# A change to a kernel

A Trainium2 kernel in raw Bass. Each change is traced through the code before it is run; then its result is given, and at the end why.

## The inputs

From the reference program:

~~~python
D_MODEL = 1024
BATCH = 1
SEQ = 256
DEPTH = 2
HEAD_DIM = 64
NSA_HEADS = 8
NSA_GROUPS = 2
CMP_BLOCK = 32
CMP_STRIDE = 16
CMP_HIDDEN = 256
SEL_BLOCK = 64
SEL_TOPK = 8
NSA_WINDOW = 512
SWA_HEADS = 8
SWA_GROUPS = 2
SWA_WINDOW = 128
FOX_HEADS = 8
FOX_GATE_BIAS = 3.0
Q_BLOCK = 128
REL_BUCKETS = 32
REL_MAX_DIST = 128
D_FF = 2816
N_BRANCH = 3
LN_EPS = 1e-5
DN_ALPHA = (2 * DEPTH) ** 0.25
DN_BETA = (8 * DEPTH) ** -0.25
W_A = NSA_HEADS * HEAD_DIM
KV_A = NSA_GROUPS * HEAD_DIM
W_B = SWA_HEADS * HEAD_DIM
KV_B = SWA_GROUPS * HEAD_DIM
W_C = FOX_HEADS * HEAD_DIM
D_IN = W_A + 6 * KV_A + 3 * NSA_HEADS + W_B + 2 * KV_B + 3 * W_C + FOX_HEADS
N_MIXERS = 2
SSD_D_INNER = 2 * D_MODEL
SSD_HEAD_DIM = 64
SSD_N_HEADS = SSD_D_INNER // SSD_HEAD_DIM
SSD_N_GROUPS = 4
SSD_HEADS_PER_GROUP = SSD_N_HEADS // SSD_N_GROUPS
SSD_D_STATE = 128
SSD_D_CONV = 4
SSD_CHUNK = 128
SSD_CONV_DIM = SSD_D_INNER + 2 * SSD_N_GROUPS * SSD_D_STATE
ATT_HEAD_DIM = 64
ROPE_THETA = 500000.0
def setup_inputs(seed=0):
    out = dict(first_inputs(seed))
    for name, value in second_inputs(seed + 1).items():
        if name != "x":
            out[name + "_2"] = value
    return out
def setup_inputs(seed=0):
    import zlib
    import numpy as np
    out = dict(_drawn_inputs(seed))
    spreads = {}
    factors = {'cmp_pe_k': 28.302,
     'cmp_pe_v': 5.167,
     'swa_sinks': 7.675,
     'fox_b_f': 39.64,
     'b_gate': 51.826,
     'ssd_conv_b_2': 3.151,
     'ssd_d_2': 30.103,
     'ssd_norm_w_2': 5.033,
     'moe_b_router_group_2': 18.366,
     'moe_b_router_expert_2': 6.492}
    for name, (base, spread) in spreads.items():
        noise = np.random.default_rng([zlib.crc32(name.encode()), seed]).standard_normal(out[name].shape)
        drawn = base * np.exp(spread * noise) if base else spread * noise
        out[name] = jnp.asarray(drawn.astype(out[name].dtype))
    for name, factor in factors.items():
        out[name] = (out[name] * factor).astype(out[name].dtype)
    return out
~~~

## The kernel

This version passes the check below. Parts that the changes do not touch are left out, as marked.

~~~python
from contextlib import ExitStack
import numpy as np
import concourse.bass as bass
from concourse import mybir
F32 = mybir.dt.float32
F32R = mybir.dt.float32r
I32 = mybir.dt.int32
ALU = mybir.AluOpType
ACT = mybir.ActivationFunctionType
AX = mybir.AxisListType.X
P = 128
D = 1024
# ... lines 13 to 16 left out
HD = 64
SCALE = HD ** -0.5
NEG = -1e30
D_FF = 2816
CHUNK = 256
# ... lines 22 to 25 left out
NC_CMP = 15
# ... lines 27 to 37 left out
    def __init__(self, sem, credit=0):
        self.sem = sem
        self.base = credit
        self.issued = credit
    def one(self):
        self.issued += 1
        return 1
    def at(self, n):
        return self.base + n
class Chain:
    def __init__(self, sem):
        self.sem = sem
        self.n = 0
    def link(self, eng, ins):
        self.n += 1
        ins.then_inc(self.sem, 1)
        eng.wait_ge(self.sem, self.n)
class WeightStream:
# ... lines 56 to 63 left out
    def slot(self, pos):
        return self.ring[:, pos % RING, :]
# ... lines 66 to 84 left out
    def ready(self, pe, pos):
        pe.wait_ge(self.landed[pos % RING], self.value[pos])
def cols8(ap):
    return ap.rearrange("p (k n) -> p k n", k=8)
# ... lines 89 to 132 left out
        self.ident = sb("ident", [P, P])
# ... lines 134 to 136 left out
        self.tiny = sb("tiny", [P, 64])
        self.taken = 0
        self.etaken = 0
        self.ps = ctx.enter_context(nc.psum_tensor("ps", [P, 8, 512], F32))
# ... lines 141 to 147 left out
        self.small = self.counted("small_loads_landed")
# ... lines 149 to 182 left out
        self.aux_pe = self.counted("aux_tensor_steps")
        self.aux_act = self.counted("aux_scalar_steps")
        self.aux_dve = self.counted("aux_vector_steps")
# ... lines 186 to 208 left out
    def take(self, n):
        v = self.arena[:, self.taken:self.taken + n]
        self.taken += n
        assert self.taken <= 14600, self.taken
        return v
# ... lines 214 to 218 left out
def window(view, offset, dims):
    return bass.AP(view.tensor, view.offset + offset, [view.ap[0]] + dims)
def setup_stage(c):
    nc, a, ps = c.nc, c.a, c.ps
# ... lines 223 to 229 left out
    with nc.Block() as block:
        @block.sync
        def _(sp):
            sp.dma_start(c.x[:, :, :], a["x"][0].rearrange("(t p) n -> p t n", p=P)).then_inc(c.small.sem, 16)
            sp.dma_start(c.ident[:, :], a["c_ident"]).then_inc(c.small.sem, 16)
            sp.dma_start(rb[0:32, :], a["rel_bias"]).then_inc(c.small.sem, 16)
            sp.dma_start(onehot[0:32, :], a["c_onehot"]).then_inc(c.small.sem, 16)
            sp.dma_start(bmask[0:16, :], a["c_bmask"]).then_inc(c.small.sem, 16)
            sp.dma_start(E_v[:, 16, :], a["c_causal"]).then_inc(c.small.sem, 16)
            sp.dma_start(c.tri[:, :, :], a["c_tri"]).then_inc(c.small.sem, 16)
            sp.dma_start(c.tiny[:, 0:2], a["c_cols"]).then_inc(c.small.sem, 16)
# ... lines 241 to 246 left out
        def _(pe):
            pe.wait_ge(c.small.sem, 16 * 8)
# ... lines 249 to 255 left out
        def _(dve):
            dve.memset(c.ones[:, :], 1.0)
            dve.memset(c.zeros[:, :], 0.0)
            dve.memset(c.tiny[:, 2:3], 0.0).then_inc(s.used, RING)
            dve.memset(c.tiny[:, 3:4], 0.0).then_inc(c.h_full.sem, 4)
            dve.memset(c.tiny[:, 8:9], 0.0).then_inc(c.units_done.sem, UNITS)
            dve.memset(c.tiny[:, 4:8], 0.0).then_inc(c.setup_dve.sem, 1)
# ... lines 263 to 297 left out
def flip_bias_stage(c):
# ... lines 299 to 302 left out
    with c.nc.Block() as block:
        @block.sync
        def _(sp):
            sp.dma_start(flip, c.a["c_flip"]).then_inc(c.small.sem, 16)
        @block.tensor
        def _(pe):
            pe.wait_ge(c.bias_landed.sem, 16)
            pe.wait_ge(c.small.sem, c.small.at(16))
            for h in range(N_TILES):
# ... lines 312 to 314 left out
                pe.matmul(c.ps[:, h % 8, 0:384], flip, E_v[:, h, :], start=True, stop=True).then_inc(c.aux_pe.sem, c.aux_pe.one())
        @block.vector
        def _(dve):
            for h in range(0, N_TILES, 2):
                dve.wait_ge(c.aux_pe.sem, c.aux_pe.at(h + 1))
                dve.tensor_copy(E_v[:, h, :], c.ps[:, h % 8, 0:384]).then_inc(c.aux_dve.sem, c.aux_dve.one())
        @block.scalar
        def _(act):
            for h in range(1, N_TILES, 2):
                act.wait_ge(c.aux_pe.sem, c.aux_pe.at(h + 1))
                act.activation(E_v[:, h, :], c.ps[:, h % 8, 0:384], ACT.Copy).then_inc(c.aux_act.sem, c.aux_act.one())
# ... lines 326 to 340 left out
def mlp_programs(c, mlp, load_norm, load_first, w_parts, x_parts, h_parts, hid, sg):
    nc, ps, s = c.nc, c.ps, c.stream
# ... lines 343 to 361 left out
    with nc.Block() as block:
# ... lines 363 to 368 left out
        def _(pe):
# ... lines 370 to 373 left out
            def chunk(i, n):
                for u, (slot, half, b) in enumerate(units(n)):
                    pe.wait_ge(c.w_split.sem, i * 6 * BODY + c.w_split.at(6 * n + u + 1))
                    w = [part(b, which, slot) for which in range(2)]
                    if u < 4:
# ... lines 379 to 381 left out
                        for k in range(KT):
                            for of_w, of_x in PARTS:
                                mm = pe.matmul(ps[:, 4 + m % 4, u % 2 * S:(u % 2 + 1) * S], w[of_w][:, k, :],
                                               x_parts[of_x][:, k, :], start=(k == 0 and (of_w, of_x) == PARTS[0]),
                                               stop=(k == KT - 1 and (of_w, of_x) == PARTS[-1]))
                    else:
                        pe.wait_ge(c.h_full.sem, i * TURN + c.h_full.at(2 * n + half + 1))
                        for t in range(TT):
                            for cols in range(2):
                                for of_w, of_h in PARTS:
                                    mm = pe.matmul(ps[:, 2 * t + cols, :], h_parts[of_h][:, half, t * P:(t + 1) * P],
                                                   w[of_w][:, cols * 512:(cols + 1) * 512], start=False, stop=False)
                    mm.then_inc(c.units_done.sem, 1)
# ... lines 395 to 399 left out
        def _(act):
            load_norm(act)
            def chunk(i, n):
                for u, (slot, half, b) in enumerate(units(n)):
# ... lines 404 to 406 left out
                    act.activation(part(b, 0, slot), source(slot, half), ACT.Copy).then_inc(c.w_hi.sem, 1)
# ... lines 408 to 412 left out
            for part_k in range(4):
                k = slice(2 * part_k, 2 * part_k + 2)
                act.activation(x_parts[0][:, k, :], c.xT[:, k, :], ACT.Copy).then_inc(c.x_hi.sem, 1)
# ... lines 416 to 453 left out
def norm_stage(c, weight, last=False):
    nc, ps, s = c.nc, c.ps, c.stream
# ... lines 456 to 459 left out
    with nc.Block() as block:
# ... lines 461 to 468 left out
        def _(dve):
            ch = c.dve_chain
            for t in range(TT):
# ... lines 472 to 474 left out
                for half in range(2):
                    ins = dve.bn_stats(stats[:, t, half, :], c.x[:, t, half * 512:(half + 1) * 512])
# ... lines 477 to 479 left out
            for t in range(TT):
                dve.wait_ge(c.std.sem, c.std.at(t + 1))
                ch.link(dve, dve.reciprocal(rstd[:, t, 0:1], rstd[:, t, 1:2]))
                ch.link(dve, dve.tensor_scalar(c.x[:, t, :], c.x[:, t, :], mv[:, t, 0:1], rstd[:, t, 0:1], ALU.subtract, ALU.mult))
                if t == 0:
                    dve.wait_ge(c.norm_loaded.sem, c.norm_loaded.at(0))
                ch.link(dve, dve.tensor_tensor(c.x[:, t, :], c.x[:, t, :], c.norm[:, 0, :], ALU.mult))
                dve.tensor_tensor(c.x[:, t, :], c.x[:, t, :], c.norm[:, 1, :], ALU.add).then_inc(c.x_new.sem, c.x_new.one())
        @block.scalar
        def _(act):
# ... lines 490 to 492 left out
            if not last:
                for t in range(TT):
                    act.wait_ge(c.xT_ps.sem, c.xT_ps.at(t + 1))
                    act.activation(c.xT[:, :, t * P:(t + 1) * P],
                                   ps[:, 4 + 2 * t:6 + 2 * t, :].rearrange("p b (k n) -> p (b k) n", k=4), ACT.Copy)
        @block.tensor
        def _(pe):
            if not last:
                for t in range(TT):
                    pe.wait_ge(c.x_new.sem, c.x_new.at(t + 1))
                    for k in range(KT):
                        m = pe.transpose(ps[:, 4 + 2 * t + k // 4, (k % 4) * P:(k % 4 + 1) * P],
                                         c.x[:, t, k * P:(k + 1) * P], c.ident[:, :])
# ... lines 506 to 510 left out
    def __init__(self, products, copy, engine, needs=(), frees=0):
        self.products = products
        self.copy = copy
        self.engine = engine
        self.needs = needs
        self.frees = frees
def run_projections(c, groups, pe=None, act=None, dve=None, banks=(4, 5, 6, 7), owed=0):
# ... lines 518 to 522 left out
    for g, grp in enumerate(groups):
        bank = c.ps[:, banks[g % nb], :]
        if pe is not None:
# ... lines 526 to 528 left out
            for pos in grp.needs:
                s.ready(pe, pos)
# ... lines 531 to 550 left out
def copier(dst, src):
    def copy(eng, bank):
        if eng.engine == mybir.EngineType.Activation:
            return eng.activation(dst, src(bank), ACT.Copy)
        return eng.tensor_copy(dst, src(bank))
    return copy
def feature_tiles(c, pos, cols, dst, engine, frees=0):
# ... lines 558 to 560 left out
class Unit:
    def __init__(self, q, k, nk, bias, values, extra=None, sink=None):
# ... lines 563 to 565 left out
        self.bias = bias
# ... lines 567 to 569 left out
def attention_stage(c, units, raw, nm, lsum, before=None):
    nc, ps, s = c.nc, c.ps, c.stream
# ... lines 572 to 578 left out
    def blocks(u):
        if units[u].nk == NC_CMP:
            return [(0, 0, 0), (1, 0, P)]
        return [(0, 0, 0), (0, P, P), (1, 0, 2 * P)]
    with nc.Block() as block:
        @block.tensor
        def _(pe):
            for step in range(n + 3):
# ... lines 587 to 599 left out
                if 0 <= u < n:
# ... lines 601 to 605 left out
                    for slot, k0, col in blocks(u):
                        m = pe.transpose(ps[0:nk, 2 + u % 2, col:col + P], p[:, slot, k0:k0 + nk], c.ident[:, :])
# ... lines 608 to 622 left out
        def _(dve):
            ch = c.dve_chain
            for step in range(n + 4):
                u = step
                if u < n:
# ... lines 628 to 632 left out
                    ins = dve.scalar_tensor_tensor(sv, lay(u, ps[:, u % 2, :]), SCALE, un.bias, ALU.mult, ALU.add)
                    ins.then_inc(c.s_ready.sem, c.s_ready.one())
                    dve.wait_ge(c.s_ready.sem, c.s_ready.at(u + 1))
                    ch.link(dve, dve.tensor_reduce(mx[u % 2], sv, AX, ALU.max))
                    if un.sink is not None:
                        ins = dve.tensor_scalar(nm[:, u, :], mx[u % 2], -1.0, un.sink, ALU.mult, ALU.min)
                    else:
                        ins = dve.tensor_scalar(nm[:, u, :], mx[u % 2], -1.0, None, ALU.mult)
                    ins.then_inc(c.nm_ready.sem, c.nm_ready.one())
                u = step - 4
                if 0 <= u < n:
                    dve.wait_ge(c.o_ps.sem, c.o_ps.at(u + 1))
                    dve.tensor_copy(raw[:, u, :, :], ps[:, 4 + u % 2, 0:2 * HD].rearrange("p (s d) -> p s d", s=2)
                                    ).then_inc(c.o_raw.sem, c.o_raw.one())
        @block.scalar
        def _(act):
            for step in range(n + 2):
                u = step
                if u < n:
                    act.wait_ge(c.nm_ready.sem, c.nm_ready.at(u + 1))
                    sv = lay(u, sb_s[u % 3])
                    for slot in range(2):
                        ins = act.activation(sv[:, slot, :], sv[:, slot, :], ACT.Exp, bias=nm[:, u, slot:slot + 1],
                                             accum_out=lsum[:, u, slot:slot + 1])
                    ins.then_inc(c.p_ready.sem, c.p_ready.one())
                u = step - 2
                if 0 <= u < n:
# ... lines 660 to 664 left out
                    act.activation(sb_pT[u % 2][0:nk, 0:w], ps[0:nk, 2 + u % 2, 0:w], ACT.Copy
                                   ).then_inc(c.pt_ready.sem, c.pt_ready.one())
    c.next_stage()
def transpose_mix(c, rows, outT, n):
    def tensor(pe):
        for g in range(n // 2):
            if g >= 4:
                pe.wait_ge(c.mixT.sem, c.mixT.at(g - 3))
            for f in range(2 * g, 2 * g + 2):
                for t in range(TT):
                    m = pe.transpose(c.ps[:, 4 + g % 4, (f % 2) * S + t * P:(f % 2) * S + (t + 1) * P],
                                     rows[:, 1 - t, f * P:(f + 1) * P], c.ident[:, :])
            m.then_inc(c.mixT_ps.sem, c.mixT_ps.one())
    def scalar(act):
        for g in range(n // 2):
            act.wait_ge(c.mixT_ps.sem, c.mixT_ps.at(g + 1))
            act.activation(outT[:, 2 * g:2 * g + 2, :], c.ps[:, 4 + g % 4, :].rearrange("p (f n) -> p f n", f=2),
                           ACT.Copy).then_inc(c.mixT.sem, c.mixT.one())
    return tensor, scalar
class MixPlan:
    def __init__(self, c, l):
        s, a = c.stream, c.a
        w = a["w_in"][l]
        def pair(c0, i):
            def part(g, h):
                lo, src = (2 * h + g) * HD, c0 + 256 * g + (2 * i + h) * HD
                return (lambda v: cols8(v)[:, :, lo:lo + HD]), w[:, src:src + HD].rearrange("(k p) n -> p k n", p=P)
# ... lines 692 to 700 left out
        self.qc = [straight(2072 + CHUNK * i) for i in range(2)]
        self.kc = [straight(2584 + CHUNK * i) for i in range(2)]
        self.vc = [straight(3096 + CHUNK * i) for i in range(2)]
        self.gf = s.add(((lambda v: cols8(v)[:, :, 0:24]), w[:, 1280:1304].rearrange("(k p) n -> p k n", p=P)),
                        ((lambda v: cols8(v)[:, :, 24:32]), w[:, 3608:3616].rearrange("(k p) n -> p k n", p=P)))
        self.cw1 = [[s.add(col_piece(a[name][l][r * D:(r + 1) * D, :], 0)) for r in range(2)]
                    for name in ("cmp_k_w1", "cmp_v_w1")]
        self.cw2 = s.add(((lambda v: v[:, 0:P].rearrange("p (j n) -> p j n", j=2)), a["cmp_k_w2"][l].rearrange("(j p) n -> p j n", p=P)),
                         ((lambda v: v[:, P:2 * P].rearrange("p (j n) -> p j n", j=2)), a["cmp_v_w2"][l].rearrange("(j p) n -> p j n", p=P)))
        self.proj_end = len(s.loads)
        self.br = []
        self.gate = []
        for b, name in enumerate(("w_br_a", "w_br_b", "w_br_c")):
            self.br.append([s.add(row_piece(a[name][l], r * 2 * P)) for r in range(2)])
            self.gate.append([s.add(col_piece(a["w_gate"][l], b * D + CHUNK * i)) for i in range(4)])
        self.out = [s.add(row_piece(a["w_out"][l], r * 2 * P)) for r in range(4)]
        self.end = len(s.loads)
def mix_buffers(c):
    c.taken = 0
    b = {}
    b["qT"] = c.take(12 * S).rearrange("p (i n) -> p i n", i=12)
    b["kT"] = c.take(7 * S).rearrange("p (i n) -> p i n", i=7)
    b["v"] = c.take(3 * 2 * P).rearrange("p (v t n) -> p v t n", v=3, t=2)
    b["vc"] = c.take(2 * 512).rearrange("p (t n) -> p t n", t=2)
# ... lines 725 to 731 stand in the diff
    b["bf"] = c.take(8)
    b["sinks"] = c.take(8)
    b["bgate"] = c.take(24)
    b["lf"] = c.take(16).rearrange("p (t n) -> p t n", t=2)
    b["lt"] = c.take(32).rearrange("p (k t n) -> p k t n", k=2, t=2)
    b["cT"] = c.take(2 * S).rearrange("p (k n) -> p k n", k=2)
    b["G"] = c.take(48).rearrange("p (s n) -> p s n", s=2)
    b["nm"] = c.take(2 * N_UNITS).rearrange("p (u s) -> p u s", s=2)
    b["lsum"] = c.take(2 * N_UNITS).rearrange("p (u s) -> p u s", s=2)
    b["es"] = c.take(16).rearrange("p (u s) -> p u s", s=2)
    b["raw"] = c.take(N_UNITS * 2 * HD).rearrange("p (u s d) -> p u s d", u=N_UNITS, s=2)
    return b
def mix_projection_stage(c, plan, b, l):
    nc, s, a = c.nc, c.stream, c.a
    def pair_tiles(pos, i0, last):
        def cols(k, j):
            return cols8(s.slot(pos))[:, k, j * P:(j + 1) * P]
        return feature_tiles(c, pos, cols, b["qT"][:, i0:i0 + 2, :], "act", 1)
    def straight_tiles(pos, dst):
        return feature_tiles(c, pos, lambda k, j: cols8(s.slot(pos))[:, k, j * P:(j + 1) * P], dst, "act", 1)
    def kv_tile(pos, ik, iv):
        w = cols8(s.slot(pos))
# ... lines 754 to 759 left out
    def compress_input():
        w = cols8(s.slot(plan.cmp))
        return Group(lambda bank: [[(bank[64 * par:64 * par + 64, q * P:(q + 1) * P], w[:, k, q * HD:(q + 1) * HD],
                                     c.xT[:, k, par:S:2]) for k in range(KT)] for q in range(4) for par in range(2)],
                     copier(b["z2"], lambda bank: bank), "dve", (plan.cmp,), 1)
    def value_rows(pos, i):
        w = cols8(s.slot(pos))
        return Group(lambda bank: [[(bank[:, t * S:(t + 1) * S], c.xT[:, k, t * P:(t + 1) * P], w[:, k, :])
                                    for k in range(KT)] for t in range(TT)],
                     copier(b["vc"][:, :, i * CHUNK:(i + 1) * CHUNK], lambda bank: bank.rearrange("p (t n) -> p t n", t=2)),
                     "dve", (pos,), 1)
    wgf = cols8(s.slot(plan.gf))
# ... lines 772 to 775 left out
              + kv_tile(plan.slc, 0, 0) + kv_tile(plan.win, 1, 1)
              + [pair_tiles(plan.qb[i], 4 + 2 * i, False) for i in range(2)] + kv_tile(plan.kvb, 2, 2)
              + [straight_tiles(plan.qc[i], b["qT"][:, 8 + 2 * i:10 + 2 * i, :]) for i in range(2)]
              + [straight_tiles(plan.kc[i], b["kT"][:, 3 + 2 * i:5 + 2 * i, :]) for i in range(2)]
              + [value_rows(plan.vc[i], i) for i in range(2)] + [gf])
    with nc.Block() as block:
        @block.sync
        def _(sp):
            s.issue(sp, plan.cw1[0][0] + AHEAD)
        @block.tensor
        def _(pe):
            _, owed = run_projections(c, groups, pe=pe)
            settle(c, pe, owed)
        @block.scalar
        def _(act):
            for dst, src in ((b["pe"], a["c_pe"][l]), (b["bf"], a["fox_b_f"][l].partition_broadcast(P)),
                             (b["sinks"], a["swa_sinks"][l].partition_broadcast(P)), (b["bgate"], a["c_bgate"][l])):
                act.dma_start(dst, src).then_inc(c.small.sem, 16)
            run_projections(c, groups, act=act)
        @block.vector
        def _(dve):
            run_projections(c, groups, dve=dve)
    c.small.issued += 64
# ... lines 799 to 830 stand in the diff
            pe.wait_ge(c.aux_act.sem, c.aux_act.at(3))
            for g in range(2):
                for j in range(2):
                    pe.matmul(ps[64 * g:64 * g + 64, 7, 0:NC_CMP], w2[:, 0, j, :], hidT[:, 0, j, g * NC_CMP:(g + 1) * NC_CMP],
                              start=(j == 0), stop=(j == 1))
            for g in range(2):
                for j in range(2):
                    pe.matmul(ps[0:NC_CMP, 7, 64 + g * HD:64 + (g + 1) * HD], hidT[:, 1, j, g * NC_CMP:(g + 1) * NC_CMP],
                              w2[:, 1, j, :], start=(j == 0), stop=(j == 1))
            pe.drain().then_inc(c.aux_pe.sem, c.aux_pe.one())
            pe.drain().then_inc(s.used, 1)
# ... lines 842 to 875 stand in the diff
            dve.tensor_copy(b["kcT"], ps[:, 7, 0:NC_CMP])
            dve.tensor_copy(b["vcmp"][0:NC_CMP, :, :], ps[0:NC_CMP, 7, 64:64 + 2 * HD].rearrange("p (g n) -> p g n", g=2))
    c.next_stage()
def mix_units(c, b):
    def bias(h):
        return window(c.E[:, :], h * 384, [[P, 2], [1, S]])
    units = []
    for branch in range(3):
        for h in range(8):
            g, i = h // 4, h % 4
            lo = 64 * g
            q = (lambda t, i=i, lo=lo: b["qT"][lo:lo + 64, i, t * P:(t + 1) * P])
            if branch < 2:
                units.append(Unit(q, b["kT"][lo:lo + 64, branch, :], S, bias(h),
                                  [b["v"][:, branch, t, g * HD:(g + 1) * HD] for t in range(TT)]))
            else:
                units.append(Unit(q, b["kcT"][lo:lo + 64, :], NC_CMP, window(c.E[:, :], h * 384 + 31, [[P, 2], [16, NC_CMP]]),
                                  [b["vcmp"][0:NC_CMP, g, :]]))
    for h in range(8):
        g, i = h // 4, h % 4
        lo = 64 * g
        q = (lambda t, i=i, lo=lo: b["qT"][lo:lo + 64, 4 + i, t * P:(t + 1) * P])
        units.append(Unit(q, b["kT"][lo:lo + 64, 2, :], S, bias(8 + h),
                          [b["v"][:, 2, t, g * HD:(g + 1) * HD] for t in range(TT)], sink=b["sinks"][:, h:h + 1]))
    for h in range(8):
        i, lo = h // 2, 64 * (h % 2)
        q = (lambda t, i=i, lo=lo: b["qT"][lo:lo + 64, 8 + i, t * P:(t + 1) * P])
        extra = (lambda t, h=h: [(b["cT"][0:8, 0, t * P:(t + 1) * P], c.ident[0:8, h:h + 1].to_broadcast([8, S])),
                                 (c.ident[0:8, h:h + 1].to_broadcast([8, P]), b["cT"][0:8, 1, :])])
        units.append(Unit(q, b["kT"][lo:lo + 64, 3 + i, :], S, bias(16),
# ... lines 906 to 909 left out
def mix_combine_stage(c, b):
    nc = c.nc
    raw, nm, lsum, es, G = b["raw"], b["nm"], b["lsum"], b["es"], b["G"]
    rows = c.arena[:, 0:2 * 1536].rearrange("p (s n) -> p s n", s=2)
    outT_v = raw[:, 0:24, :, :].rearrange("p u s d -> p (u s d)").rearrange("p (f n) -> p f n", f=12)
    tensor, scalar = transpose_mix(c, rows, outT_v, 12)
    with nc.Block() as block:
        @block.vector
        def _(dve):
            ch = c.dve_chain
            dve.tensor_tensor(es, nm[:, 24:32, :], spread(b["sinks"], 2), ALU.subtract).then_inc(c.aux_dve.sem, c.aux_dve.one())
            dve.wait_ge(c.aux_act.sem, c.aux_act.at(1))
            ch.link(dve, dve.tensor_tensor(lsum[:, 24:32, :], lsum[:, 24:32, :], es, ALU.add))
            ch.link(dve, dve.tensor_scalar(lsum, lsum, 1e-30, None, ALU.max))
            ch.link(dve, dve.reciprocal(lsum, lsum))
            ch.link(dve, dve.tensor_scalar(lsum[:, 16:24, 1], lsum[:, 16:24, 1], c.tiny[:, 0:1], None, ALU.mult))
            for br, col in ((0, 1), (1, 2), (2, 0)):
                gv = bass.AP(G.tensor, G.offset + col, [G.ap[0], [3, 8], [24, 2]])
                ins = dve.tensor_tensor(lsum[:, 8 * br:8 * br + 8, :], lsum[:, 8 * br:8 * br + 8, :], gv, ALU.mult)
            ch.link(dve, ins)
            def head_rows(m):
                return rows[:, :, m * 512:(m + 1) * 512].rearrange("p s (h d) -> p h s d", h=8)
            def scaled(dst, u0):
                return dve.tensor_tensor(dst, raw[:, u0:u0 + 8, :, :], spread(lsum[:, u0:u0 + 8, :], HD), ALU.mult)
# ... lines 934 to 936 left out
            scaled(raw[:, 8:16, :, :], 8)
            ch.link(dve, scaled(raw[:, 16:24, :, :], 16))
            ch.link(dve, dve.tensor_tensor(raw[:, 8:16, :, :], raw[:, 8:16, :, :], raw[:, 16:24, :, :], ALU.add))
            dve.tensor_tensor(head_rows(0), head_rows(0), raw[:, 8:16, :, :], ALU.add).then_inc(c.mix.sem, c.mix.one())
        @block.scalar
        def _(act):
            act.wait_ge(c.aux_dve.sem, c.aux_dve.at(1))
            act.activation(es, es, ACT.Exp).then_inc(c.aux_act.sem, c.aux_act.one())
# ... lines 945 to 951 left out
def mix_merge_stage(c, plan, b, outT, load_norm):
    nc, s, ps = c.nc, c.stream, c.ps
# ... lines 954 to 956 left out
    with nc.Block() as block:
# ... lines 958 to 961 left out
        def _(pe):
            for g in range(24):
# ... lines 964 to 967 left out
                if f == 0:
                    for pos in plan.br[br]:
                        s.ready(pe, pos)
                if f % 2 == 0:
                    s.ready(pe, plan.gate[br][f // 2])
                w = cols8(s.slot(plan.gate[br][f // 2]))
# ... lines 974 to 984 left out
            for r in range(4):
                s.ready(pe, plan.out[r])
# ... lines 987 to 997 left out
        def _(act):
            load_norm(act)
            for g in range(24):
# ... lines 1001 to 1003 left out
                act.activation(sgm[g % 2], ps[:, 4 + g % 4, 0:S], ACT.Sigmoid, bias=b["bgate"][:, g:g + 1]
                               ).then_inc(c.gate_act.sem, c.gate_act.one())
        @block.vector
        def _(dve):
            ch = c.dve_chain
            for g in range(24):
# ... lines 1010 to 1014 left out
                else:
                    tmp = tmps[g % 2]
                    dve.wait_ge(c.merged.sem, c.merged.at(g - 1))
                    ch.link(dve, dve.tensor_tensor(tmp, out, sgm[g % 2], ALU.mult))
                    dve.tensor_tensor(mT[:, f, :], mT[:, f, :], tmp, ALU.add).then_inc(c.merged.sem, c.merged.one())
    c.next_stage()
def token_mix(c, plan, l, load_norm):
# ... lines 1022 to 1024 left out
    attention_stage(c, mix_units(c, b), b["raw"], b["nm"], b["lsum"])
    outT = mix_combine_stage(c, b)
    mix_merge_stage(c, plan, b, outT, load_norm)
class SsdPlan:
    def __init__(self, c):
        s, a = c.stream, c.a
        w = a["ssd_w_in_2"][0]
        self.z = [s.add(col_piece(w, CHUNK * i)) for i in range(8)]
        self.xbc = [s.add(col_piece(w, 2048 + CHUNK * i)) for i in range(12)]
# ... lines 1034 to 1037 left out
def ssd_mixer(c, plan, load_norm):
    nc, s, ps, a = c.nc, c.stream, c.ps, c.a
# ... lines 1040 to 1062 left out
    def z_group(i):
        w = cols8(s.slot(plan.z[i]))
# ... lines 1065 to 1068 left out
    with nc.Block() as block:
        @block.sync
        def _(sp):
            for dst, src in ((cols[:, 0:152], a["c_ssd"]), (dtb, a["ssd_dt_bias_2"][0].partition_broadcast(P)),
                             (alog, a["ssd_a_log_2"][0].partition_broadcast(P))):
                sp.dma_start(dst, src).then_inc(c.small.sem, 16)
            s.issue(sp, plan.proj_end + AHEAD)
        @block.tensor
        def _(pe):
            owed = 0
            for g in range(8 + 24):
# ... lines 1080 to 1086 left out
                if is_z:
                    s.ready(pe, plan.z[g])
                    w = cols8(s.slot(plan.z[g]))
                    tiles = [(ps[:, bank, j * S:(j + 1) * S], j) for j in range(2)]
                    free = 1
                else:
                    i = g - 8
                    if i % 2 == 0:
                        s.ready(pe, plan.xbc[i // 2])
                    w = cols8(s.slot(plan.xbc[i // 2]))
# ... lines 1097 to 1107 left out
            s.ready(pe, plan.dt)
            w = cols8(s.slot(plan.dt))
# ... lines 1110 to 1119 left out
        def _(act):
# ... lines 1121 to 1124 left out
            for i in range(24):
                act.wait_ge(c.by_dve.sem, c.by_dve.at(i + 1))
                act.activation(xbc[:, i, :], conv[i % 2], ACT.Silu).then_inc(c.aux_act.sem, c.aux_act.one())
        @block.vector
        def _(dve):
            ch = c.dve_chain
            dve.wait_ge(c.small.sem, c.small.at(48))
            for i in range(24):
                dve.wait_ge(c.proj_full.sem, c.proj_full.at(8 + i + 1))
                if i >= 2:
                    dve.wait_ge(c.aux_act.sem, c.aux_act.at(i - 1))
                u, y = ps[:, 4 + i % 4, 0:S], conv[i % 2]
                ch.link(dve, dve.tensor_scalar(y, u, conv_w[:, i, 3:4], conv_b[:, i:i + 1], ALU.mult, ALU.add))
                for k in (2, 1, 0):
                    d = 3 - k
                    ins = dve.scalar_tensor_tensor(y[:, d:S], u[:, 0:S - d], conv_w[:, i, k:k + 1], y[:, d:S], ALU.mult, ALU.add)
                    if k:
                        ch.link(dve, ins)
                ins.then_inc(c.by_dve.sem, c.by_dve.one())
# ... lines 1144 to 1148 left out
    with nc.Block() as block:
        @block.scalar
        def _(act):
            ch = c.act_chain
            act.wait_ge(c.aux_dve.sem, c.aux_dve.at(1))
            ch.link(act, act.activation(dt1, dt1, ACT.Exp, scale=-1.0))
            act.activation(alog, alog, ACT.Exp).then_inc(c.aux_act.sem, c.aux_act.one())
            act.activation(dt1, dt1, ACT.Ln, bias=c.ones[:, 0:1]).then_inc(c.aux_act.sem, c.aux_act.one())
        @block.vector
        def _(dve):
            ch = c.dve_chain
            dve.scalar_tensor_tensor(dt1, dt, -1.0, dt, ALU.mult, ALU.max).then_inc(c.aux_dve.sem, c.aux_dve.one())
            dve.wait_ge(c.aux_act.sem, c.aux_act.at(2))
            ch.link(dve, dve.scalar_tensor_tensor(dt, dt, 0.0, dt1, ALU.max, ALU.add))
            dve.scalar_tensor_tensor(da, dt, -1.0, bass.AP(alog.tensor, alog.offset, [alog.ap[0], [0, 2], [1, 32]]),
                                     ALU.mult, ALU.mult).then_inc(c.aux_dve.sem, c.aux_dve.one())
# ... lines 1165 to 1170 left out
            for g in range(PG):
                dve.wait_ge(c.aux_pe.sem, c.aux_pe.at(g + 1))
                dve.tensor_tensor(cb[:, g, 0:S], ps[:, 4 + g % 4, 0:S], c.tri[:, 0, :], ALU.mult)
                dve.tensor_tensor(cb[:, g, S:384], ps[:, 4 + g % 4, S:384], c.tri[:, 1, P:S], ALU.mult).then_inc(c.by_dve.sem, c.by_dve.one())
            dve.wait_ge(c.aux_pe.sem, c.aux_pe.at(5))
# ... lines 1176 to 1179 left out
        def _(pe):
# ... lines 1181 to 1187 left out
            for g in range(PG):
                pe.matmul(ps[:, 4 + g, 0:S], xbc[:, 16 + g, 0:P], xbc[:, 20 + g, :], start=True, stop=True)
                pe.matmul(ps[:, 4 + g, S:384], xbc[:, 16 + g, P:S], xbc[:, 20 + g, P:S], start=True, stop=True
                          ).then_inc(c.aux_pe.sem, c.aux_pe.one())
            pe.wait_ge(c.aux_dve.sem, c.aux_dve.at(2))
# ... lines 1193 to 1198 left out
            m.then_inc(c.aux_pe.sem, c.aux_pe.one())
    c.next_stage()
    with nc.Block() as block:
# ... lines 1202 to 1220 left out
        def _(dve):
            ch = c.dve_chain
            for step in range(NH + 3):
# ... lines 1224 to 1236 left out
                if h >= 0 and h % 2 == 1:
                    i = h // 2
                    dve.wait_ge(c.o_ps.sem, c.o_ps.at(h + 1))
                    ins = dve.scalar_tensor_tensor(xbc[:, i, :], xbc[:, i, :], dskip[:, i:i + 1], ps[:, 2 + i % 2, 0:S], ALU.mult, ALU.add)
                    ins.then_inc(c.o_raw.sem, c.o_raw.one())
# ... lines 1242 to 1251 left out
    with nc.Block() as block:
# ... lines 1253 to 1256 left out
        def _(act):
            load_norm(act)
            for i in range(16):
                act.activation(xbc[:, i, :], zT[:, i, :], ACT.Square).then_inc(c.aux_act.sem, c.aux_act.one())
# ... lines 1261 to 1264 left out
        def _(pe):
            for g in range(PG):
                for i in range(4):
                    pe.wait_ge(c.aux_act.sem, c.aux_act.at(4 * g + i + 1))
                    m = pe.matmul(ps[:, 4 + g, 0:S], c.ones[:, :], xbc[:, 4 * g + i, :], start=(i == 0), stop=(i == 3))
                m.then_inc(c.aux_pe.sem, c.aux_pe.one())
# ... lines 1271 to 1282 left out
        def _(dve):
            ch = c.dve_chain
            for g in range(PG):
                dve.wait_ge(c.aux_pe.sem, c.aux_pe.at(g + 1))
# ... lines 1287 to 1291 left out
                for i in range(4):
                    k = 4 * g + i
                    ins = dve.scalar_tensor_tensor(zT[:, k, :], zT[:, k, :], norm_w[:, k:k + 1], rstd, ALU.mult, ALU.mult)
                ins.then_inc(c.mix.sem, c.mix.one())
# ... lines 1296 to 1310 left out
def router_stage(c, plan, l):
    nc, s, ps, a = c.nc, c.stream, c.ps, c.a
# ... lines 1313 to 1320 left out
    bias = c.take(36)
# ... lines 1322 to 1331 left out
    with nc.Block() as block:
        @block.sync
        def _(sp):
            sp.dma_start(bias[:, 0:4], a["moe_b_router_group_2"][l].partition_broadcast(P)).then_inc(c.small.sem, 16)
            sp.dma_start(bias[:, 4:36], a["moe_b_router_expert_2"][l].partition_broadcast(P)).then_inc(c.small.sem, 16)
            sp.dma_start(first, a["c_first"]).then_inc(c.small.sem, 16)
            sp.dma_start(iota, a["c_iota"]).then_inc(c.small.sem, 16)
            s.issue(sp, plan.router_end + AHEAD)
            sp.wait_ge(c.aux_dve.sem, c.aux_dve.at(7))
# ... lines 1341 to 1344 left out
        def _(pe):
# ... lines 1346 to 1351 left out
            m.then_inc(c.aux_pe.sem, c.aux_pe.one())
            settle(c, pe, 1)
            pe.wait_ge(c.aux_dve.sem, c.aux_dve.at(2))
# ... lines 1355 to 1358 left out
            m.then_inc(c.aux_pe.sem, c.aux_pe.one())
            pe.wait_ge(c.aux_dve.sem, c.aux_dve.at(5))
# ... lines 1361 to 1363 left out
            pe.transpose(ps[0:1, 7, 0:P], most[:, 0:1], c.ident[:, :]).then_inc(c.aux_pe.sem, c.aux_pe.one())
        @block.scalar
        def _(act):
            act.wait_ge(c.aux_dve.sem, c.aux_dve.at(1))
            act.activation(eg, eg, ACT.Exp).then_inc(c.aux_act.sem, c.aux_act.one())
            act.wait_ge(c.aux_dve.sem, c.aux_dve.at(3))
            act.activation(sc[:, 5, :], sc[:, 5, :], ACT.Exp).then_inc(c.aux_act.sem, c.aux_act.one())
        @block.vector
        def _(dve):
# ... lines 1373 to 1381 left out
            dve.wait_ge(c.small.sem, c.small.at(64))
            dve.wait_ge(c.aux_pe.sem, c.aux_pe.at(1))
# ... lines 1384 to 1387 left out
            dve.tensor_tensor(eg, lg[:, :, 0:4], over(sc[:, 0, :], 1, 4), ALU.subtract).then_inc(c.aux_dve.sem, c.aux_dve.one())
            do(dve.tensor_scalar(og, og, 1.0, -NEG, ALU.subtract, ALU.mult))
            for t in range(TT):
                ins = dve.tensor_tensor(e32[:, t, :].rearrange("p (g n) -> p g n", g=4), lg[:, t, 4:36].rearrange("p (g n) -> p g n", g=4),
                                        spread(o1[:, t, 0:4], 8), ALU.add)
            do(ins)
            dve.wait_ge(c.aux_act.sem, c.aux_act.at(1))
# ... lines 1395 to 1399 left out
            dve.tensor_tensor(mask, o1, o2, ALU.add).then_inc(c.aux_dve.sem, c.aux_dve.one())
            dve.tensor_tensor(sc[:, 5, :], sc[:, 0, :], sc[:, 3, :], ALU.subtract).then_inc(c.aux_dve.sem, c.aux_dve.one())
            dve.wait_ge(c.aux_act.sem, c.aux_act.at(2))
# ... lines 1403 to 1406 left out
            dve.tensor_tensor(w32, o1, over(sc[:, 6, :], 1, 32), ALU.mult).then_inc(c.aux_dve.sem, c.aux_dve.one())
            dve.wait_ge(c.aux_pe.sem, c.aux_pe.at(2))
# ... lines 1409 to 1412 left out
            dve.tensor_reduce(most[:, 0:1], slots[:, :, 0:32], mybir.AxisListType.XY, ALU.max).then_inc(c.aux_dve.sem, c.aux_dve.one())
            dve.wait_ge(c.aux_pe.sem, c.aux_pe.at(3))
            do(dve.tensor_copy(gT[0:32, :], ps[0:32, 5, 0:S]))
            do(dve.tensor_reduce(most[0:1, 2:3], ps[0:1, 7, 0:P], AX, ALU.max))
            dve.tensor_copy(sT[0:32, :], ps[0:32, 5, S:2 * S]).then_inc(c.aux_dve.sem, c.aux_dve.one())
            dve.tensor_scalar(c.over[0:1, 0:1], most[0:1, 2:3], float(SLOTS), None, ALU.is_ge).then_inc(c.aux_dve.sem, c.aux_dve.one())
# ... lines 1419 to 1423 left out
def experts_stage(c, mlp, l, load_norm, slots, iota):
    nc, ps, s = c.nc, c.ps, c.stream
# ... lines 1426 to 1462 left out
    with nc.Block() as block:
# ... lines 1464 to 1569 left out
        def _(act):
# ... lines 1571 to 1574 left out
            def packed():
# ... lines 1576 to 1580 left out
                def tokens_out(count):
                    act.wait_ge(K.gathered, count)
                    act.activation(xe, ps[:, 4:6, :].rearrange("p b (k n) -> p (b k) n", k=4), ACT.Copy).then_inc(K.xe_full, 1)
                tokens_out(1)
                with act.Fori(0, TURNS) as i:
# ... lines 1586 to 1589 left out
                    act.activation(hT, ps[:, 6, :].rearrange("p (j n) -> p j n", j=4), ACT.Copy).then_inc(K.hT_full, 1)
                    tokens_out(i + 2)
                    act.wait_ge(s.used, i * RING + (p0 + RING))
                    act.activation(y[:, 512:D], ps[:, 6, :], ACT.Copy).then_inc(K.y_full[1], 1)
# ... lines 1594 to 1651 left out
def dilated_mixer(c, plan, load_norm):
    nc, s, ps, a = c.nc, c.stream, c.ps, c.a
# ... lines 1654 to 1656 left out
    raw = c.take(24 * 2 * HD).rearrange("p (u s d) -> p u s d", u=24, s=2)
# ... lines 1658 to 1690 left out
    with nc.Block() as block:
        @block.sync
        def _(sp):
            for dst, src in ((masks, a["c_dilated"]), (rotm, a["c_rot"]), (pos_i, a["positions_2"][0].partition_broadcast(P))):
                sp.dma_start(dst, src).then_inc(c.small.sem, 16)
# ... lines 1696 to 1701 left out
        def _(act):
            run_projections(c, groups, act=act)
            act.wait_ge(c.aux_dve.sem, c.aux_dve.at(2))
# ... lines 1705 to 1707 left out
        def _(dve):
            ch = c.dve_chain
            dve.wait_ge(c.small.sem, c.small.at(48))
            ch.link(dve, dve.tensor_copy(ang, pos_i))
            ch.link(dve, dve.tensor_scalar(ang, ang, c.tiny[:, 1:2], None, ALU.mult))
            for out, shift in ((sinT, 0.0), (cosT, 0.25)):
# ... lines 1714 to 1720 left out
                dve.tensor_scalar(out, red, -3.1415925, None, ALU.max).then_inc(c.aux_dve.sem, c.aux_dve.one())
    c.small.issued += 48
    c.next_stage()
    with nc.Block() as block:
        @block.tensor
        def _(pe):
            for i in range(24):
                if i >= 4:
                    pe.wait_ge(c.by_dve.sem, c.by_dve.at(i - 3))
                pe.matmul(ps[:, 4 + i % 4, 0:S], rotm, qk[:, i, :], start=True, stop=True).then_inc(c.aux_pe.sem, c.aux_pe.one())
        @block.vector
        def _(dve):
            ch = c.dve_chain
            for i in range(24):
                dve.wait_ge(c.aux_pe.sem, c.aux_pe.at(i + 1))
                ins = dve.tensor_tensor(rot[:, (i % 2) * S:(i % 2 + 1) * S], ps[:, 4 + i % 4, 0:S], sinT, ALU.mult)
                ins.then_inc(c.by_dve.sem, c.by_dve.one())
# ... lines 1738 to 1758 left out
    with nc.Block() as block:
# ... lines 1760 to 1763 left out
        def _(dve):
# ... lines 1765 to 1769 left out
            for g in range(3):
                ins = dve.tensor_tensor(w[:, g, :], top, nmv[:, g, :], ALU.subtract)
            ins.then_inc(c.aux_dve.sem, c.aux_dve.one())
            dve.wait_ge(c.aux_act.sem, c.aux_act.at(1))
# ... lines 1774 to 1777 left out
            for g in range(3):
                ins = dve.tensor_tensor(w[:, g, :], w[:, g, :], den, ALU.mult)
            do(ins)
            hr = rows.rearrange("p s (h d) -> p h s d", h=8)
            for g in range(3):
                rg = raw[:, 8 * g:8 * g + 8, :, :]
                ins = dve.tensor_tensor(hr if g == 0 else rg, rg, spread(w[:, g, :].rearrange("p (u s) -> p u s", s=2), HD), ALU.mult)
            do(ins)
            do(dve.tensor_tensor(raw[:, 8:16, :, :], raw[:, 8:16, :, :], raw[:, 16:24, :, :], ALU.add))
            dve.tensor_tensor(hr, hr, raw[:, 8:16, :, :], ALU.add).then_inc(c.mix.sem, c.mix.one())
        @block.scalar
        def _(act):
            load_norm(act)
            act.wait_ge(c.aux_dve.sem, c.aux_dve.at(1))
            act.activation(w, w, ACT.Exp).then_inc(c.aux_act.sem, c.aux_act.one())
# ... lines 1793 to 1924 left out
~~~

## The check

Each version is built for the chip and then run in the instruction-level simulator with its race detector on. The run must end, and the outputs must be finite and agree with the reference within bounds. A version can fail by a data race, a semaphore race, a deadlock, NaN or inf, wrong values, a read of memory that it has not written, or a refusal by the build. The simulator fills memory that was never written with NaN and refuses most reads of bytes that still belong to an earlier tile.

## Change 1, to the kernel above

~~~diff
--- before.py
+++ after.py
@@ -725,7 +725,7 @@
     b["z2"] = c.take(4 * P)
     b["gf"] = c.take(2 * 32).rearrange("p (t n) -> p t n", t=2)
     b["hidT"] = c.take(2 * 2 * 30).rearrange("p (v j n) -> p v j n", v=2, j=2)
-    b["hb"] = c.take(4)
+    b["hrow"] = c.take(CHUNK)
     b["kcT"] = c.take(15)
     b["vcmp"] = c.take(2 * HD).rearrange("p (g n) -> p g n", g=2)
     b["pe"] = c.take(32)
@@ -799,32 +799,33 @@
     c.next_stage()
 def mix_small_stage(c, plan, b):
     nc, s, ps = c.nc, c.stream, c.ps
-    z2, hidT = b["z2"], b["hidT"]
+    z2, hidT, hrow = b["z2"], b["hidT"], b["hrow"]
+    zc = window(b["raw"], 0, [[16 * 2 * NC_CMP, 2], [2 * NC_CMP, 16], [1, 2 * NC_CMP]])
     with nc.Block() as block:
         @block.sync
         def _(sp):
             s.issue(sp, plan.proj_end + AHEAD)
         @block.tensor
         def _(pe):
-            pe.wait_ge(c.small.sem, c.small.at(0))
-            for v in range(2):
-                for r in range(2):
-                    s.ready(pe, plan.cw1[v][r])
-                for j in range(2):
-                    def w1(m):
-                        return cols8(s.slot(plan.cw1[v][m // 8]))[:, m % 8, j * P:(j + 1) * P]
-                    for m in range(16):
-                        pe.matmul(ps[:, 4 + v, j * 32:j * 32 + 30], w1(m), window(z2, v * 2 * P + m, [[P, 2], [8, NC_CMP]]),
-                                  start=(m == 0), stop=(m == 15))
-                    for m in range(16):
-                        mm = pe.matmul(ps[:, 4 + v, j * 32 + 30:j * 32 + 31], w1(m), b["pe"][:, v * 16 + m:v * 16 + m + 1],
-                                       start=(m == 0), stop=(m == 15))
-                mm.then_inc(c.aux_pe.sem, c.aux_pe.one())
+            pe.wait_ge(c.aux_dve.sem, c.aux_dve.at(1))
+            for m in range(16):
+                for v in range(2):
+                    if m % 8 == 0:
+                        s.ready(pe, plan.cw1[v][m // 8])
+                    mm = pe.matmul(ps[64 * v:64 * v + 2 * NC_CMP, 4 + v, 0:CHUNK], zc[:, v, m, :], cols8(s.slot(plan.cw1[v][m // 8]))[:, m % 8, :],
+                                   start=(m == 0), stop=(m == 15))
+            mm.then_inc(c.aux_pe.sem, c.aux_pe.one())
             pe.wait_ge(c.aux_dve.sem, c.aux_dve.at(3))
             for t in range(TT):
                 mm = pe.matmul(ps[0:8, 6, 0:S], b["lf"][:, t, :], c.tri[:, t, :], start=(t == 0), stop=(t == 1))
                 if t == 0:
                     mm.then_inc(s.used, 4)
+            mm.then_inc(c.aux_pe.sem, c.aux_pe.one())
+            pe.wait_ge(c.aux_act.sem, c.aux_act.at(2))
+            for v in range(2):
+                r = slice(64 * v, 64 * v + 2 * NC_CMP)
+                for j in range(2):
+                    mm = pe.transpose(ps[:, 5, (2 * v + j) * 32:(2 * v + j) * 32 + 2 * NC_CMP], hrow[r, j * P:(j + 1) * P], c.ident[r, r])
             mm.then_inc(c.aux_pe.sem, c.aux_pe.one())
             s.ready(pe, plan.cw2)
             w2 = s.slot(plan.cw2).rearrange("p (v j n) -> p v j n", v=16, j=2)
@@ -842,34 +843,37 @@
         @block.scalar
         def _(act):
             ch = c.act_chain
-            act.wait_ge(c.aux_dve.sem, c.aux_dve.at(1))
+            act.wait_ge(c.aux_dve.sem, c.aux_dve.at(2))
             ch.link(act, act.activation(b["lt"][:, 1, :, :], b["lt"][:, 1, :, :], ACT.Exp, scale=-1.0))
             act.activation(b["lt"][:, 1, :, :], b["lt"][:, 1, :, :], ACT.Ln, bias=c.ones[:, 0:1]).then_inc(c.aux_act.sem, c.aux_act.one())
+            act.wait_ge(c.aux_pe.sem, c.aux_pe.at(1))
             for v in range(2):
-                act.wait_ge(c.aux_pe.sem, c.aux_pe.at(v + 1))
-                for j in range(2):
-                    ins = act.activation(b["hb"][:, 2 * v + j:2 * v + j + 1], ps[:, 4 + v, j * 32 + 30:j * 32 + 31], ACT.Copy)
-                ch.link(act, ins)
-                for j in range(2):
-                    ins = act.activation(hidT[:, v, j, :], ps[:, 4 + v, j * 32:j * 32 + 30], ACT.Gelu_apprx_tanh,
-                                         bias=b["hb"][:, 2 * v + j:2 * v + j + 1])
-                ins.then_inc(c.aux_act.sem, c.aux_act.one())
+                r = slice(64 * v, 64 * v + 2 * NC_CMP)
+                ins = act.activation(hrow[r, :], ps[r, 4 + v, 0:CHUNK], ACT.Gelu_apprx_tanh)
+            ins.then_inc(c.aux_act.sem, c.aux_act.one())
+            act.wait_ge(c.aux_pe.sem, c.aux_pe.at(3))
+            act.activation(hidT, ps[:, 5, 0:P].rearrange("p (v j n) -> p v j n", v=2, j=2)[:, :, :, 0:2 * NC_CMP],
+                           ACT.Copy).then_inc(c.aux_act.sem, c.aux_act.one())
             for t in range(TT):
                 act.activation(b["G"][:, 1 - t, :], b["gf"][:, t, 0:24], ACT.Sigmoid)
         @block.vector
         def _(dve):
             ch = c.dve_chain
             dve.wait_ge(c.small.sem, c.small.at(0))
+            for v in range(2):
+                ins = dve.tensor_tensor(window(b["raw"], v * 16 * 2 * NC_CMP, [[2 * NC_CMP, 16], [NC_CMP, 2], [1, NC_CMP]]),
+                                        window(z2, v * 2 * P, [[1, 16], [P, 2], [8, NC_CMP]]),
+                                        window(b["pe"], v * 16, [[1, 16], [0, 2], [0, NC_CMP]]), ALU.add)
+            ins.then_inc(c.aux_dve.sem, c.aux_dve.one())
             for t in range(TT):
                 ins = dve.tensor_tensor(b["lt"][:, 0, t, :], b["gf"][:, t, 24:32], b["bf"], ALU.add)
             ch.link(dve, ins)
             dve.scalar_tensor_tensor(b["lt"][:, 1, :, :], b["lt"][:, 0, :, :], -1.0, b["lt"][:, 0, :, :], ALU.mult, ALU.max).then_inc(c.aux_dve.sem, c.aux_dve.one())
             ch.link(dve, dve.tensor_scalar(b["sinks"], b["sinks"], -1.0, None, ALU.mult))
-            dve.memset(c.tiny[:, 8:9], 0.0).then_inc(c.aux_dve.sem, c.aux_dve.one())
             dve.wait_ge(c.aux_act.sem, c.aux_act.at(1))
             dve.scalar_tensor_tensor(b["lf"], b["lt"][:, 0, :, :], 0.0, b["lt"][:, 1, :, :], ALU.min, ALU.subtract
                                      ).then_inc(c.aux_dve.sem, c.aux_dve.one())
-            dve.wait_ge(c.aux_pe.sem, c.aux_pe.at(3))
+            dve.wait_ge(c.aux_pe.sem, c.aux_pe.at(2))
             for k, sign in enumerate((1.0, -1.0)):
                 dve.tensor_scalar(b["cT"][0:8, k, :], ps[0:8, 6, 0:S], sign / SCALE, None, ALU.mult)
             dve.wait_ge(c.aux_pe.sem, c.aux_pe.at(4))
~~~

### Trace

1. The diff, in order.
 - `mix_buffers`: `hb` (4 columns) becomes `hrow` (256).
 - `mix_small_stage` head: `zc`, a window on `raw` with dims [480,2],[30,16],[1,30].
 - Tensor: the `small` wait goes. A wait on `aux_dve` 1 comes in, then 32 matmuls into banks 4 and 5 with `zc` stationary and w1 moving. The cumulative-sum matmul keeps bank 6. Four transposes of `hrow` go into bank 5.
 - Scalar: `aux_dve` 2 replaces 1; Gelu goes PSUM to `hrow`; one copy goes bank 5 to `hidT`.
 - Vector: two adds of `z2` and `pe` into `zc`; the `tiny` memset goes; the `aux_pe` wait changes from 3 to 2.

2. Space: does `take` still stay under 14600? qT 3072, kT 1792, v 768, vc 1024 give 6656. z2 512, gf 64, hidT 120, hrow 256, kcT 15, vcmp 128, pe 32 give 7783. bf, sinks and bgate add 40, lf and lt 48, cT 512: 8383. G 48, nm and lsum 160, es 16: 8607. raw, for 24+8+8 = 40 units, is 5120: 13727 columns. That is 873 below the assert. Whether `attention_stage` takes arena columns in lines 572 to 578 is left out. The printed sum fits.

3. Is `raw` free to hold `zc`? `zc` covers columns 0 to 959 of 5120. The first printed writer of `raw` is the `attention_stage` copy `dve.tensor_copy(raw[:, u, :, :], ...)`, in a later block after `c.next_stage()`. The projection block writes qT, kT, v, vc, z2, gf and the four DMA targets, none inside `raw`. The reader of `zc` is PE in this same block, whose later increments close the stage.

4. Are the new values the right ones? The old moving operand was `window(z2, v*2*P + m, [[P,2],[8,15]])`. The new in0 starts at v*256 with [[1,16],[128,2],[8,15]], so at (m,g,n) it reads v*256+m+128g+8n, the same element. The last trip, v=1, m=15, g=1, n=14, reads 256+15+128+112 = 511, the last column of z2. The output address is 480v+30m+15g+n, which `zc[:, v, m, :]` reads back with column 15g+n. The `pe` operand reads column 16v+m with two zero steps, the column the old 31st matmul used. So (z+pe)·w1 equals z·w1 plus the old bias. Each operand has three free dims, as `scaled` and `head_rows` also need.

5. Who orders `pe` and `z2` for the new reader? `dve.wait_ge(c.small.sem, c.small.at(0))` stands before the adds, and the DMAs for `pe` end in `small`. z2 comes from DVE itself in the earlier block. The wait removed from PE protected only its direct read of `pe`, which is gone; `lf` reaches PE through `aux_dve` 3.

6. Semaphore counts. `aux_dve`: the second add gives 1, the `lt` scalar_tensor_tensor 2, `lf` 3. PE waits 1 and 3, ACT waits 2, and the deleted memset carried the old 2. `aux_pe`: compression 1, sums 2, transposes 3, the final drain 4. ACT waits 1 and 3; DVE waits 2 and 4. `aux_act`: Ln 1, second Gelu 2, `hidT` 3. DVE waits 1; PE waits 2 and 3. Every number meets the producer it names, each semaphore with one incrementing engine.

7. Can these waits form a cycle? DVE reaches 2 unaided; ACT does Ln and gives 1; DVE makes `lf` and gives 3. PE needs only `aux_dve` 1 for compression and 3 for sums, then `aux_act` 2. ACT gets to 2 from `aux_pe` 1, already given. ACT then waits for `aux_pe` 3, which follows. No cycle.

8. Weight slots: the order is now k r0, v r0 at m=0 and k r1, v r1 at m=8. All four must be resident before `mm.then_inc(s.used, 4)`. The old code also gave those four back only on the t=0 sum matmul, so the load demand is unchanged. `ready` tests a semaphore per slot, so asking out of load order loses nothing. The +4 sits on a matmul behind the last w1 matmul; the Trainium skill's tensor page says matmuls complete in program order.

9. PSUM accumulation: do the interleaved groups clear each other? v=0 writes bank 4, partitions 0 to 29; v=1 writes bank 5, partitions 64 to 93. The PSUM page confines a start's clearing to the bank and quadrants written, so the groups are separate. Output is 256 fp32, half a bank. The M=30 output at partition 64 is a legal column start.

10. Bank conflicts between engines: ACT reads banks 4 and 5 after `aux_pe` 1, while PE may write bank 6. PE writes bank 5 again only after `aux_act` 2, on the second Gelu; the first precedes it on a strict FIFO queue. DVE reads bank 6 after `aux_pe` 2 while PE writes bank 5. ACT reads bank 5 after `aux_pe` 3, while PE's next target is bank 7. None overlap.

11. Transposes: `hrow[r, j*P:(j+1)*P]` is [30,128] and `c.ident[r, r]` is [30,30], both starting at partition 0 or 64, with the diagonal inside the slice. Output [128,30] lands at columns 0, 32, 64, 96. ACT reads 30 of each 32, so the unwritten two are skipped, and `hidT` is filled whole with v, j, 15g+n. `hrow` partitions 30 to 63 are never read.

12. Do v=0 and v=1 use different row tiles into one bank? Yes: K=30 at rows 0 and 64, both into bank 5, all quadrants. The PSUM page warns that TensorE writes from different row tiles into one bank can collide, and nothing waits between them. Does the check see it? The unchanged fox units print evidence: q and k at `lo` = 64 and the `extra` products at `b["cT"][0:8, ...]` belong to one unit's scores, read from bank `u % 2`. The exact matmuls stand in left-out lines. That pattern is in the passing version, so a report on this ground is possible rather than expected. Column regions are disjoint and nothing accumulates, so the simulated bytes come out right.

13. Neighbours: Exp to Ln keeps its link. Gelu reads no ACT-written SBUF, so the dropped `hb` link leaves no hazard. The `sinks` link remains. No printed line still names `hb`.

14. Weighing: values, counts and ownership agree. The riskiest new access is the transpose pair into bank 5; against ACT it is closed by `pe.wait_ge(c.aux_act.sem, c.aux_act.at(2))`, with the row-tile concern left as a modest risk. The forecast is a pass.

Verdict before the run: it passes the check (chance of passing: 85 in 100).

### Result

The version failed with a data race.

~~~text
PsumBankConflict: PSUM bank conflict (core 0): PE WRITE(ps) and the earlier PE WRITE(ps) both use PSUM bank 5, partitions 0-31, and nothing orders them: the earlier instruction is PE instruction #1725 and engine PE is only synchronized with PE instructions through #1721. PSUM collision: two Tensor Engine matmuls from different row tiles (stationary operands at SBUF partitions 0 and 64, tiling mode 32x128) write the same PSUM bank quadrant (partitions 0-127 and 0-127) without ordering. The PE array runs different row tiles of one tiling mode concurrently; on trn2 this is NRT error 1004 (PSUM_COLLISION) at 4 or more fp32 columns per matmul and silently wrong sums at 1-2 columns.
Prior Instruction I-2383 :  PE Matmult out=[dt.float32@ps_set+2592:[[4096, 128], [1, 30]]] in=[dt.float32@ident_set:[[128, 30], [1, 30]], dt.float32@arena_1_set+7480:[[14600, 30], [1, 128]]] start_tensor_calc=True stop_tensor_calc=True is_transpose=True tile_size=(32, 128) tile_position=(0, 0) 
Current Instruction I-2384 :  PE Matmult out=[dt.float32@ps_set+2624:[[4096, 128], [1, 30]]] in=[dt.float32@ident_set+8256:[[128, 30], [1, 30]], dt.float32@arena_1_set+941752:[[14600, 30], [1, 128]]] start_tensor_calc=True stop_tensor_calc=True is_transpose=True tile_size=(32, 128) tile_position=(64, 0) 
~~~

## Trying a fix

Step 12 found this fault. The message's offsets 2592 and 2624 are bank 5, columns 32 and 64: `v=0, j=1` from row tile 0, then `v=1, j=0` from row tile 64. A repair must give each row tile its own bank; bank 4 is free after `aux_act` 2.

~~~diff
--- before.py
+++ after.py
@@ -826,5 +826,5 @@
                 r = slice(64 * v, 64 * v + 2 * NC_CMP)
                 for j in range(2):
-                    mm = pe.transpose(ps[:, 5, (2 * v + j) * 32:(2 * v + j) * 32 + 2 * NC_CMP], hrow[r, j * P:(j + 1) * P], c.ident[r, r])
+                    mm = pe.transpose(ps[:, 4 + v, j * 32:j * 32 + 2 * NC_CMP], hrow[r, j * P:(j + 1) * P], c.ident[r, r])
             mm.then_inc(c.aux_pe.sem, c.aux_pe.one())
             s.ready(pe, plan.cw2)
@@ -853,5 +853,5 @@
             ins.then_inc(c.aux_act.sem, c.aux_act.one())
             act.wait_ge(c.aux_pe.sem, c.aux_pe.at(3))
-            act.activation(hidT, ps[:, 5, 0:P].rearrange("p (v j n) -> p v j n", v=2, j=2)[:, :, :, 0:2 * NC_CMP],
+            act.activation(hidT, ps[:, 4:6, 0:64].rearrange("p v (j n) -> p v j n", j=2)[:, :, :, 0:2 * NC_CMP],
                            ACT.Copy).then_inc(c.aux_act.sem, c.aux_act.one())
             for t in range(TT):
~~~

Row tile 0 now writes only bank 4 and row tile 64 only bank 5. Both Gelu reads are over at `aux_act` 2, and the copy starts at `aux_pe` 3, after all four transposes. Counts and space stay as they were. The copy's source now steps 512 columns between values of `v`, which keeps `hidT` in the same order. A fault later in the stage could still have been hidden, but the traced counts and values make a pass likely. Chance of passing: 90 in 100.

The patched version passed the check.

The run bears out the bank clash between row tiles, and nothing hidden behind it showed; it does not cover a chip, where the patched version was not run. The patch cures the fault without a new wait and gives up no part of the change. "A repair must give each row tile its own bank" is too strong: one bank with a semaphore wait between the `v=0` and `v=1` transposes would also order them. Neither hunk was tested alone.

## Why change 1 failed

The deciding rule is on the Trainium skill's PSUM page: different row tiles of one tiling mode may not write one PSUM bank and quadrant at the same time, and software must order them. Completion in program order does not. Before the change, every printed matmul of this stage contracted over all 128 partitions, so none of them formed such a pair.

A chip would be harmed too: these transposes write 30 columns each, and that page measured error 1004 at 4 or more fp32 columns per matmul. This kernel on a chip: not run.

The trace in hindsight. Step 12 found the exact pair and cited the right warning. It then played it down: "a report on this ground is possible rather than expected". It inferred the checker's tolerance from the fox units, while admitting that their "exact matmuls stand in left-out lines". Nor was "That pattern is in the passing version" shown: the printed fox slices have 64 and 8 rows, so they need not share a tiling mode. It also argued that disjoint columns leave the simulated bytes right. The rule goes by bank and quadrant, and a race detector need not wait for wrong bytes. The printed slice `r = slice(64 * v, 64 * v + 2 * NC_CMP)`, the fixed bank 5 and the absence of a wait settled the case.

Step 10 covered only conflicts between engines. Step 14 left the row-tile concern as "a modest risk" and closed the pair only against ACT, though the conflict is PE against PE.

Step 4's "old 31st matmul" is misnamed: the old bias came from a second loop of 16 matmuls, which wrote the 31st output column (index 30); the `pe` column that the step names is right. The counts in steps 2 and 6 recount correctly.

To carry over. When a change makes matmuls or transposes take operands from different start partitions (0 and 64 here) with fewer than 128 rows, check that no two from different row tiles of one tiling mode write the same PSUM bank and quadrant without a wait or an explicit drain between them, even at disjoint columns.
